# Modulated layer: two gated FFNs around a convolution and bidirectional delta-rule mixer

A Trainium2 kernel in Tile, and a series of changes to it. Each change is traced through the code, then its result is given.

The kernel keeps the activation as `[P, KT, T]` and runs a gated FFN, a mixer and a second gated FFN, each on an RMS-normalised, modulated copy `uh`, `ul` split into high and low parts for three-term matmuls. In the mixer, `build` prepares a head (short convolutions, transposes, decay matrices, `nl` and `at`), `invert` and `merge` invert the triangular blocks of a pair of heads, and `scan` walks the four chunks in both directions and writes the gated result into `yb`. A four-trip loop computes the convolution branch and stores it in the DRAM tile `yad`; the `mg` block then reads `yad` and `yb` and forms the new `h`. Matmuls run on the tensor engine into PSUM banks, with the scalar, vector and GpSimd engines around them. Semaphores are generated from tracked overlaps between tiles, and each tag's slots are handed out at first writes in code order.

## The inputs

The reference program's inputs, by name, type and shape:

~~~text
x: float32 [1, 512, 1024]
c: float32 [1, 1024]
w_ada: float32 [1, 1024, 9216]
b_ada: float32 [1, 9216]
norm_ffn1: float32 [1, 1024]
w_ffn1_up: float32 [1, 1024, 5632]
w_ffn1_down: float32 [1, 2816, 1024]
norm_mix: float32 [1, 1024]
w_in: float32 [1, 1024, 7712]
conv_a: float32 [1, 3, 512]
conv_dn: float32 [1, 5, 3072]
a_log_fwd: float32 [1, 8]
dt_bias_fwd: float32 [1, 8]
a_log_bwd: float32 [1, 8]
dt_bias_bwd: float32 [1, 8]
dn_norm: float32 [1, 128]
w_a_out: float32 [1, 512, 1024]
w_b_out: float32 [1, 1024, 1024]
w_out: float32 [1, 1024, 1024]
norm_ffn2: float32 [1, 1024]
w_ffn2_up: float32 [1, 1024, 5632]
w_ffn2_down: float32 [1, 2816, 1024]
norm_final: float32 [1024]
~~~

## The kernel

This version passes the check below.

~~~python
from contextlib import ExitStack
import concourse.bass as bass
import concourse.tile as tile
from concourse import mybir
from concourse._compat import with_exitstack
F32 = mybir.dt.float32
F32R = mybir.dt.float32r
I32 = mybir.dt.int32
ACT = mybir.ActivationFunctionType
ALU = mybir.AluOpType
AX = mybir.AxisListType
PSUM = bass.MemoryType.PSUM
DRAM = bass.MemoryType.DRAM
P = 128
T = 512
D = 1024
KT = D // P
FF = 2816
FT = FF // P
NC = T // P
H = 8
EPS = 1e-6
WOFF = 1000
@with_exitstack
def tile_layer(
    ctx: ExitStack,
    tc: tile.TileContext,
    xT,
    cT,
    w_ada,
    b_ada,
    norms,
    dnn,
    w1u,
    w1d,
    w_in,
    w_ba,
    cva,
    cvd,
    hp,
    w_ao,
    w_bo,
    w_o,
    w2u,
    w2d,
    out,
):
    nc = tc.nc
    pe, act, dve, pool = nc.tensor, nc.scalar, nc.vector, nc.gpsimd
    def open_pool(stack, name, bufs=1, **kw):
        return stack.enter_context(tc.tile_pool(name=name, bufs=bufs, **kw))
    const = open_pool(ctx, "const")
    wraw = open_pool(ctx, "wraw", bufs=4)
    wsp = open_pool(ctx, "wsp", bufs=2)
    upool = open_pool(ctx, "upool")
    big = open_pool(ctx, "big")
    sm = {}
    psum = open_pool(ctx, "psum", bufs=3, space=PSUM)
    psx = open_pool(ctx, "psx", bufs=1, space=PSUM)
    psum_ch = open_pool(ctx, "psum_ch", bufs=3, space=PSUM)
    def bank(tag="acc", pool_=None):
        return (pool_ or psum).tile([P, 512], F32, tag=tag, name=tag)
    ones = const.tile([P, P], F32, name="ones")
    pool.memset(ones[:], 1.0)
    ident = const.tile([P, P], F32, name="ident")
    pool.affine_select(out=ident[:], in_=ones[:], pattern=[[-1, P]], compare_op=ALU.is_equal,
                       fill=0.0, base=0, channel_multiplier=1)
    tri = const.tile([P, 2, P], F32, name="tri")
    pool.affine_select(out=tri[:, 0, :], in_=ones[:], pattern=[[1, P]], compare_op=ALU.is_ge,
                       fill=0.0, base=0, channel_multiplier=-1)
    pool.affine_select(out=tri[:, 1, :], in_=ones[:], pattern=[[-1, P]], compare_op=ALU.is_ge,
                       fill=0.0, base=0, channel_multiplier=1)
    mhalf = const.tile([P, 32], F32, name="mhalf")
    pool.memset(mhalf[:], -0.5)
    c_sb = const.tile([P, KT], F32, name="c_sb")
    nc.sync.dma_start(c_sb[:], cT)
    b_sb = const.tile([P, 72], F32, name="b_sb")
    nc.scalar.dma_start(b_sb[:], b_ada)
    nw = const.tile([P, 4, KT], F32, name="nw")
    nc.scalar.dma_start(nw[:], norms)
    dn_w = const.tile([P, 1], F32, name="dn_w")
    nc.scalar.dma_start(dn_w[:], dnn)
    cva_sb = const.tile([P, 4, 3], F32, name="cva_sb")
    nc.scalar.dma_start(cva_sb[:], cva)
    cvd_sb = const.tile([P, 24, 5], F32, name="cvd_sb")
    nc.scalar.dma_start(cvd_sb[:], cvd)
    hp_sb = const.tile([P, 2, 16], F32, name="hp_sb")
    nc.scalar.dma_start(hp_sb[:], hp.unsqueeze(0).to_broadcast([P, 2, 16]))
    h = big.tile([P, KT, T], F32, tag="big", name="h")
    nc.sync.dma_start(h[:, 0:4, :], xT[:, 0:4, :])
    nc.scalar.dma_start(h[:, 4:8, :], xT[:, 4:8, :])
    cs = const.tile([P, KT], F32, name="cs")
    act.activation(out=cs[:], in_=c_sb[:], func=ACT.Silu)
    mod = const.tile([P, 72], F32, name="mod")
    ga = const.tile([P, 3, KT], F32, name="ga")
    def ada_block(n):
        acc = sm["p"].tile([P, 512], F32, tag="t", name="ada")
        for q in range(4):
            raw = wraw.tile([P, 2, 512], F32, tag="raw", name="raw")
            nc.sync.dma_start(raw[:], w_ada[n, q])
            for i in range(2):
                k = 2 * q + i
                if k == 0:
                    dve.tensor_scalar(out=acc[:], in0=raw[:, i, :], scalar1=cs[:, 0:1], scalar2=None,
                                      op0=ALU.mult)
                else:
                    dve.scalar_tensor_tensor(out=acc[:], in0=raw[:, i, :], scalar=cs[:, k : k + 1],
                                             in1=acc[:], op0=ALU.mult, op1=ALU.add)
        ps = bank("tp", psx)
        for i in range(4):
            pe.matmul(ps[:, i : i + 1], acc[:, i * P : (i + 1) * P], ones[:, 0:1], start=True, stop=True)
        dve.tensor_tensor(out=mod[:, 4 * n : 4 * n + 4], in0=ps[:, 0:4], in1=b_sb[:, 4 * n : 4 * n + 4],
                          op=ALU.add)
    def mod_scale(i):
        dve.scalar_tensor_tensor(out=ga[:, i, :], in0=mod[:, 24 * i + 8 : 24 * i + 16], scalar=1.0,
                                 in1=nw[:, i, :], op0=ALU.add, op1=ALU.mult)
    def mod_gate(i):
        dve.tensor_scalar(out=mod[:, 24 * i + 16 : 24 * i + 24], in0=mod[:, 24 * i + 16 : 24 * i + 24],
                          scalar1=0.5, scalar2=None, op0=ALU.mult)
    def weight(src, nk, eng=None):
        with tc.high_priority(WOFF):
            raw = wraw.tile([P, nk, P], F32, tag="raw", name="raw")
            (eng or nc.sync).dma_start(raw[:], src)
            hi = wsp.tile([P, nk, P], F32R, tag="hi", name="hi")
            act.copy(hi[:], raw[:])
            lo = wsp.tile([P, nk, P], F32R, tag="lo", name="lo")
            dve.tensor_sub(lo[:], raw[:], hi[:].bitcast(F32))
        return hi, lo
    def product(ps, w, rhs, k0, nk, first, last):
        (wh, wl), (rh, rl) = w, rhs
        for k in range(nk):
            a, b = first and k == 0, last and k == nk - 1
            pe.matmul(ps[:], wh[:, k, :], rl[:, k0 + k, :], start=a, stop=False)
            pe.matmul(ps[:], wh[:, k, :], rh[:, k0 + k, :], start=False, stop=False)
            pe.matmul(ps[:], wl[:, k, :], rh[:, k0 + k, :], start=False, stop=b)
    def split(hi, lo, src):
        act.copy(hi, src)
        dve.tensor_sub(lo, src, hi.bitcast(F32))
    def square_in(ssum, hk, k):
        if k == 0:
            act.activation(out=ssum[:], in_=hk, func=ACT.Square)
        else:
            sq = sm["p"].tile([P, T], F32, tag="sq", name="sq")
            act.activation(out=sq[:], in_=hk, func=ACT.Square)
            dve.tensor_add(ssum[:], ssum[:], sq[:])
    def rstd_bcast(ssum):
        ps = bank("tp", psx)
        for i in range(NC):
            pe.matmul(ps[:, i : i + 1], ssum[:, i * P : (i + 1) * P], ones[:, 0:1], start=True, stop=True)
        ms = sm["p"].tile([P, NC], F32, tag="ms", name="ms")
        dve.tensor_scalar(out=ms[:], in0=ps[:, 0:NC], scalar1=1.0 / D, scalar2=EPS, op0=ALU.mult,
                          op1=ALU.add)
        rs = sm["p"].tile([P, NC], F32, tag="rs", name="rs")
        pool.tensor_tensor(out=rs[:], in0=ms[:], in1=mhalf[:, 0:NC], op=ALU.pow)
        diag = sm["p"].tile([P, NC, P], F32, tag="sq", name="diag")
        for i in range(NC):
            dve.tensor_scalar(out=diag[:, i, :], in0=ident[:], scalar1=rs[:, i : i + 1], scalar2=None,
                              op0=ALU.mult)
        bc = bank("tp", psx)
        pe.matmul(bc[:], ones[:], diag[:].rearrange("p a b -> p (a b)"), start=True, stop=True)
        return bc
    def modulated(h, ssum, i):
        uh = upool.tile([P, KT, T], F32R, tag="uh", name="uh")
        ul = upool.tile([P, KT, T], F32R, tag="ul", name="ul")
        bc = rstd_bcast(ssum)
        for k in range(KT):
            t = sm["p"].tile([P, T], F32, tag="t", name="t")
            sh = mod[:, 24 * i + k : 24 * i + k + 1]
            dve.scalar_tensor_tensor(out=t[:], in0=h[:, k, :], scalar=ga[:, i, k : k + 1], in1=bc[:],
                                     op0=ALU.mult, op1=ALU.mult)
            act.activation(out=uh[:, k, :], in_=t[:], func=ACT.Identity, bias=sh)
            dve.scalar_tensor_tensor(out=ul[:, k, :], in0=t[:], scalar=sh, in1=uh[:, k, :].bitcast(F32),
                                     op0=ALU.add, op1=ALU.subtract)
        return uh, ul
    def ffn(st, u, h, wu, wd, gate0, ssum, hook=None):
        gp = open_pool(st, "gp")
        tp = open_pool(st, "ftp", bufs=2)
        gh = gp.tile([P, FT, T], F32R, name="gh")
        gl = gp.tile([P, FT, T], F32R, name="gl")
        for j in range(FT):
            ps = []
            for s in range(2):
                w = weight(wu[2 * j + s], KT)
                ps.append(bank())
                product(ps[-1], w, u, 0, KT, True, True)
            if hook:
                hook(j)
            sa = tp.tile([P, T], F32, tag="sa", name="sa")
            act.activation(out=sa[:], in_=ps[0][:], func=ACT.Silu)
            dve.tensor_mul(sa[:], sa[:], ps[1][:])
            split(gh[:, j, :], gl[:, j, :], sa[:])
        for m in range(KT):
            ps = bank()
            for k0, nk in ((0, 8), (8, 8), (16, 6)):
                w = weight(wd[m, :, k0 : k0 + nk, :], nk)
                product(ps, w, (gh, gl), k0, nk, k0 == 0, k0 == 16)
            dve.scalar_tensor_tensor(out=h[:, m, :], in0=ps[:], scalar=mod[:, gate0 + m : gate0 + m + 1],
                                     in1=h[:, m, :], op0=ALU.mult, op1=ALU.add)
            square_in(ssum, h[:, m, :], m)
    def mixer(st, u, h, ssum):
        uh, ul = u
        dnc = open_pool(st, "dnc")
        scr = open_pool(st, "scr", bufs=2, space=DRAM)
        hsave = scr.tile([P, KT, T], F32, tag="hsave", name="hsave")
        nc.scalar.dma_start(hsave[:], h[:])
        yb = big.tile([P, H, T], F32, tag="big", name="yb")
        yad = scr.tile([P, 4, T], F32, tag="yad", name="yad")
        def project(i):
            ps = bank()
            product(ps, weight(w_in[i], KT), u, 0, KT, True, True)
            return ps
        with ExitStack() as dd:
            beta = dnc.tile([P, NC, 16], F32, name="beta")
            G = dnc.tile([P, 2, NC, H], F32, name="G")
            eG = dnc.tile([P, 2, NC, H], F32, name="eG")
            dt = open_pool(dd, "dt")
            raw = dt.tile([P, KT, 32], F32, tag="bar", name="bar")
            nc.sync.dma_start(raw[:], w_ba)
            bhi = dt.tile([P, KT, 32], F32R, tag="bah", name="bah")
            blo = dt.tile([P, KT, 32], F32R, tag="bal", name="bal")
            split(bhi[:], blo[:], raw[:])
            ps = bank()
            for k in range(KT):
                pe.matmul(ps[0:32, :], bhi[:, k, :], ul[:, k, :], start=k == 0, stop=False)
                pe.matmul(ps[0:32, :], bhi[:, k, :], uh[:, k, :], start=False, stop=False)
                pe.matmul(ps[0:32, :], blo[:, k, :], uh[:, k, :], start=False, stop=k == KT - 1)
            bat = dt.tile([32, T], F32, tag="bat", name="bat")
            act.copy(bat[:], ps[0:32, :])
            ps = bank("tp", psx)
            for c in range(NC):
                pe.transpose(ps[:, 32 * c : 32 * c + 32], bat[:, P * c : P * c + P], ident[0:32, 0:32])
            tb = ps[:, 0 : 32 * NC].rearrange("p (c x) -> p c x", c=NC)
            act.activation(out=beta[:], in_=tb[:, :, 0:16], func=ACT.Sigmoid)
            x = dt.tile([P, NC, 16], F32, tag="spx", name="spx")
            dve.tensor_tensor(out=x[:], in0=tb[:, :, 16:32],
                              in1=hp_sb[:, 1, :].unsqueeze(1).to_broadcast([P, NC, 16]), op=ALU.add)
            nea = dt.tile([P, 16], F32, tag="nea", name="nea")
            act.activation(out=nea[:], in_=hp_sb[:, 0, :], func=ACT.Exp)
            e = dt.tile([P, NC, 16], F32, tag="spe", name="spe")
            act.activation(out=e[:], in_=x[:], func=ACT.Abs)
            act.activation(out=e[:], in_=e[:], func=ACT.Exp, scale=-1.0)
            s = dt.tile([P, NC, 16], F32, tag="sps", name="sps")
            dve.tensor_scalar(out=s[:], in0=e[:], scalar1=2.0, scalar2=None, op0=ALU.add)
            dve.reciprocal(s[:], s[:])
            dve.tensor_mul(s[:], s[:], e[:])
            s2 = dt.tile([P, NC, 16], F32, tag="sp2", name="sp2")
            dve.tensor_mul(s2[:], s[:], s[:])
            dve.tensor_scalar(out=e[:], in0=s2[:], scalar1=1.0 / 17, scalar2=None, op0=ALU.mult)
            for n in (15, 13, 11, 9, 7, 5, 3):
                dve.scalar_tensor_tensor(out=e[:], in0=e[:], scalar=1.0 / n, in1=s2[:], op0=ALU.add,
                                         op1=ALU.mult)
            dve.scalar_tensor_tensor(out=e[:], in0=e[:], scalar=1.0, in1=s[:], op0=ALU.add, op1=ALU.mult)
            dve.tensor_scalar(out=x[:], in0=x[:], scalar1=0.0, scalar2=None, op0=ALU.max)
            dve.scalar_tensor_tensor(out=x[:], in0=e[:], scalar=2.0, in1=x[:], op0=ALU.mult, op1=ALU.add)
            g = dt.tile([P, 2, NC, H], F32, tag="g", name="g")
            for d in range(2):
                dve.scalar_tensor_tensor(
                    out=g[:, d], in0=x[:, :, d * H : d * H + H], scalar=-1.0,
                    in1=nea[:, d * H : d * H + H].unsqueeze(1).to_broadcast([P, NC, H]),
                    op0=ALU.mult, op1=ALU.mult)
            ps = bank("tp", psx)
            for d in range(2):
                pe.matmul(ps[:, 32 * d : 32 * d + 32], tri[:, d, :], g[:, d].rearrange("p c h -> p (c h)"),
                          start=True, stop=True)
            act.copy(G[:].rearrange("p d c h -> p (d c h)"), ps[:, 0:64])
            act.activation(out=eG[:], in_=G[:], func=ACT.Exp)
            ps = bank("tp", psx)
            pe.transpose(ps[0:64, 0:P], G[:].rearrange("p d c h -> p (d c h)"), ident[:])
            gt = dt.tile([64, P], F32, tag="gt", name="gt")
            act.copy(gt[:], ps[0:64, 0:P])
            grow = scr.tile([2 * NC, H, P], F32, tag="grow", name="grow")
            nc.sync.dma_start(grow[:].rearrange("a h p -> (a h) p"), gt[:])
        with ExitStack() as dn:
            cp = open_pool(dn, "cp", bufs=2)
            slot = open_pool(dn, "slot", bufs=4)
            wk = open_pool(dn, "wk", bufs=2)
            one = open_pool(dn, "one", bufs=1)
            t64 = [[one.tile([P, 8, 64], F32, name=f"t64_{z}") for z in range(2)]]
            fin = [one.tile([P, 8, P], F32, name=f"fin{i}") for i in range(2)]
            for i in range(2):
                pool.memset(t64[0][i][:], 0.0)
                pool.memset(fin[i][:], 0.0)
            def short_conv(i):
                ps = project(12 + i)
                pre = cp.tile([P, T + 4], F32, tag="pre", name="pre")
                pool.memset(pre[:, 0:2], 0.0)
                pool.memset(pre[:, T + 2 : T + 4], 0.0)
                act.copy(pre[:, 2 : T + 2], ps[:])
                acc = cp.tile([P, T], F32, tag="cacc", name="cacc")
                act.activation(out=acc[:], in_=pre[:, 0:T], func=ACT.Copy, scale=cvd_sb[:, i, 0:1])
                for w in range(1, 5):
                    dve.scalar_tensor_tensor(out=acc[:], in0=pre[:, w : w + T], scalar=cvd_sb[:, i, w : w + 1],
                                             in1=acc[:], op0=ALU.mult, op1=ALU.add)
                return acc
            def build(hd):
                s = {}
                cq = short_conv(hd)
                ck = short_conv(8 + hd)
                cv = short_conv(16 + hd)
                qT = wk.tile([P, T], F32, tag="qT", bufs=1, name="qT")
                act.activation(out=qT[:], in_=cq[:], func=ACT.Silu)
                kT = s["kT"] = slot.tile([P, T], F32, tag="kT", name="kT")
                act.activation(out=kT[:], in_=ck[:], func=ACT.Silu)
                vT = wk.tile([P, T], F32, tag="vT", bufs=1, name="vT")
                act.activation(out=vT[:], in_=cv[:], func=ACT.Silu)
                Gb = wk.tile([P, 8, P], F32, tag="Gb", bufs=1, name="Gb")
                nc.sync.dma_start(Gb[:], grow[:, hd, :].unsqueeze(0).to_broadcast([P, 8, P]))
                ss = slot.tile([P, 2, NC], F32, tag="ss", name="ss")
                junk = one.tile([P, P], F32, tag="junk", name="junk")
                def tok(src, dst, sq):
                    ps = bank("tp", psx)
                    for c in range(NC):
                        pe.transpose(ps[:, c * P : c * P + P], src[:, c * P : c * P + P], ident[:])
                    if dst is not None:
                        act.copy(dst[:].rearrange("p c x -> p (c x)"), ps[:])
                    if sq is not None:
                        for c in range(NC):
                            act.activation(out=junk[:], in_=ps[:, c * P : c * P + P], func=ACT.Square,
                                           accum_out=ss[:, sq, c : c + 1])
                kt = s["kt"] = slot.tile([P, NC, P], F32, tag="kt", name="kt")
                tok(kT, kt, 0)
                vt = s["vt"] = slot.tile([P, NC, P], F32, tag="vt", name="vt")
                tok(vT, vt, None)
                tok(qT, None, 1)
                st_ = s["st"] = slot.tile([P, 8, 8], F32, tag="st", name="st")
                dve.tensor_scalar(out=ss[:], in0=ss[:], scalar1=EPS, scalar2=None, op0=ALU.add)
                s["ssq"] = ss
                pool.tensor_tensor(out=st_[:, 0, 0:NC], in0=ss[:, 0], in1=mhalf[:, 0:NC], op=ALU.pow)
                rk = st_[:, 0, 0:NC]
                dve.tensor_mul(st_[:, 1, 0:NC], ss[:, 0], rk)
                rk2 = st_[:, 0, NC : 2 * NC]
                dve.tensor_mul(rk2, rk, rk)
                ns, sb, nr, wj, el = (st_[:, 2], st_[:, 3, 0:NC], st_[:, 4], st_[:, 5], st_[:, 6])
                brk = st_[:, 1, NC : 2 * NC]
                s.update(rk=rk, rki=st_[:, 1, 0:NC], ns=ns, sb=sb, nr=nr, wj=wj, el=el, brk=brk)
                for d in range(2):
                    dve.scalar_tensor_tensor(out=ns[:, d * NC : d * NC + NC], in0=beta[:, :, d * H + hd],
                                             scalar=-1.0, in1=rk2, op0=ALU.mult, op1=ALU.mult)
                    dve.scalar_tensor_tensor(out=nr[:, d * NC : d * NC + NC], in0=eG[:, d, :, hd],
                                             scalar=-1.0, in1=rk, op0=ALU.mult, op1=ALU.mult)
                dve.tensor_scalar(out=sb, in0=ns[:, NC : 2 * NC], scalar1=-1.0, scalar2=None, op0=ALU.mult)
                dve.tensor_mul(brk, beta[:, :, hd], rk)
                for d in range(2):
                    last = (P - 1, 0)[d]
                    dve.tensor_sub(wj[:, d * NC : d * NC + NC], Gb[:, d * NC : d * NC + NC, last],
                                   G[:, d, :, hd])
                    dve.tensor_copy(el[:, d * NC : d * NC + NC], Gb[:, d * NC : d * NC + NC, last])
                act.activation(out=wj, in_=wj, func=ACT.Exp)
                act.activation(out=el, in_=el, func=ACT.Exp)
                dve.tensor_mul(wj[:, NC : 2 * NC], wj[:, NC : 2 * NC], sb)
                E = []
                for d, lim, scale in ((0, ALU.max, -1.0), (1, ALU.min, 1.0), (0, ALU.min, 1.0)):
                    m = wk.tile([P, NC, P], F32, tag="E", bufs=3, name="E")
                    for c in range(NC):
                        dve.tensor_scalar(out=m[:, c, :], in0=Gb[:, d * NC + c, :],
                                          scalar1=G[:, d, c, hd : hd + 1], scalar2=0.0, op0=ALU.subtract,
                                          op1=lim)
                    act.activation(out=m[:], in_=m[:], func=ACT.Exp, scale=scale)
                    E.append(m)
                e1, eb, e2 = E
                pool.affine_select(out=eb[:], in_=eb[:], pattern=[[0, NC], [-1, P]], compare_op=ALU.is_ge,
                                   fill=0.0, base=0, channel_multiplier=1)
                pool.affine_select(out=e2[:], in_=e2[:], pattern=[[0, NC], [1, P]], compare_op=ALU.is_ge,
                                   fill=0.0, base=0, channel_multiplier=-1)
                act.activation(out=Gb[:], in_=Gb[:], func=ACT.Exp)
                qs = s["qs"] = slot.tile([P, 2, T], F32, tag="qs", name="qs")
                pool.tensor_tensor(out=qs[:], in0=Gb[:].rearrange("p (d c) x -> p d (c x)", d=2),
                                   in1=qT[:].unsqueeze(1).to_broadcast([P, 2, T]), op=ALU.mult)
                nl = s["nl"] = slot.tile([P, 2, NC, P], F32, tag="nl", bufs=2, name="nl")
                at = s["at"] = slot.tile([P, 2, NC, P], F32, tag="at", name="at")
                for c2 in range(2):
                    ps = bank("kq", psx)
                    pk = ps[:].rearrange("p (c z x) -> p c z x", c=2, z=2)
                    for i in range(2):
                        c = 2 * c2 + i
                        sl = slice(c * P, c * P + P)
                        pe.matmul(pk[:, i, 0, :], kT[:, sl], kT[:, sl], start=True, stop=True)
                        pe.matmul(pk[:, i, 1, :], kT[:, sl], qT[:, sl], start=True, stop=True)
                    for i in range(2):
                        c = 2 * c2 + i
                        for d, m in ((0, e1), (1, eb)):
                            dve.scalar_tensor_tensor(out=nl[:, d, c, :], in0=pk[:, i, 0, :],
                                                     scalar=ns[:, d * NC + c : d * NC + c + 1],
                                                     in1=m[:, c, :], op0=ALU.mult, op1=ALU.mult)
                    for d, m in ((0, e2), (1, eb)):
                        dve.tensor_tensor(out=at[:, d, 2 * c2 : 2 * c2 + 2, :], in0=pk[:, :, 1, :],
                                          in1=m[:, 2 * c2 : 2 * c2 + 2, :], op=ALU.mult)
                return s
            def invert(heads):
                nb = 32 * len(heads)
                dl = scr.tile([2, P, 8, P], F32, tag="dl", name="dl")
                for i, s in enumerate(heads):
                    nc.sync.dma_start(dl[i], s["nl"][:].rearrange("p d c x -> p (d c) x"))
                A = one.tile([nb, 32, 32], F32, tag="A", name="A")
                for i in range(len(heads)):
                    for b in range(4):
                        lo = 32 * i + 8 * b
                        src = dl[i, 32 * b : 32 * b + 32, :, 32 * b : 32 * b + 32]
                        nc.sync.dma_start(A[lo : lo + 8], src.rearrange("r n x -> n r x"))
                pool.affine_select(out=A[:], in_=A[:], pattern=[[1, 32], [-1, 32]], compare_op=ALU.is_gt,
                                   fill=0.0, base=0, channel_multiplier=0)
                dve.memset(A[:].rearrange("p a b -> p (a b)")[:, 0 : 32 * 32 : 33], 1.0)
                for j in range(1, 31):
                    n = 31 - j
                    tmp = one.tile([nb, 240], F32, tag="tmp", name="tmp")
                    tv = tmp[:, 0 : n * j].rearrange("p (n j) -> p n j", n=n)
                    dve.tensor_tensor(out=tv, in0=A[:, j + 1 : 32, j : j + 1].to_broadcast([nb, n, j]),
                                      in1=A[:, j : j + 1, 0:j].to_broadcast([nb, n, j]), op=ALU.mult)
                    dve.tensor_tensor(out=A[:, j + 1 : 32, 0:j], in0=A[:, j + 1 : 32, 0:j], in1=tv,
                                      op=ALU.add)
                AT = one.tile([nb, 32, 32], F32, tag="AT", name="AT")
                act.copy(AT[:], A[:].rearrange("p a b -> p b a"))
                da = scr.tile([2, P, 32, 32], F32, tag="da", name="da")
                nc.sync.dma_start(da[0, 0:nb], A[:])
                nc.scalar.dma_start(da[1, 0:nb], AT[:])
                for i, s in enumerate(heads):
                    for z in range(2):
                        for b in range(4):
                            lo = 32 * i + 8 * b
                            co = 32 * (b % 2)
                            (nc.sync, nc.scalar)[z].dma_start(
                                t64[0][z][32 * b : 32 * b + 32, :, co : co + 32],
                                da[z, lo : lo + 8].rearrange("n r x -> r n x"))
                    merge(s, t64[0], fin[i])
            def merge(s, tt, f):
                th, tht = tt
                nl = s["nl"][:].rearrange("p d c x -> p (d c) x")
                ps = bank("tp", psx)
                w = one.tile([P, 8, 32], F32, tag="w", name="w")
                for b in range(2):
                    a0, d0 = 64 * b, 64 * b + 32
                    for n in range(8):
                        pe.matmul(ps[a0 : a0 + 32, 32 * n : 32 * n + 32], nl[d0 : d0 + 32, n, a0 : a0 + 32],
                                  tht[d0 : d0 + 32, n, 32:64], start=True, stop=True)
                    act.copy(w[a0 : a0 + 32].rearrange("p a b -> p (a b)"), ps[a0 : a0 + 32, 0:256])
                ps = bank("tp", psx)
                for b in range(2):
                    a0, d0 = 64 * b, 64 * b + 32
                    for n in range(8):
                        pe.matmul(ps[a0 : a0 + 32, 32 * n : 32 * n + 32], th[a0 : a0 + 32, n, 0:32],
                                  w[a0 : a0 + 32, n, :], start=True, stop=True)
                        pe.matmul(ps[d0 : d0 + 32, 32 * n : 32 * n + 32], w[a0 : a0 + 32, n, :],
                                  th[a0 : a0 + 32, n, 0:32], start=True, stop=True)
                    act.copy(tht[a0 : a0 + 32, :, 32:64],
                             ps[a0 : a0 + 32, 0:256].rearrange("p (a b) -> p a b", a=8))
                    act.copy(th[d0 : d0 + 32, :, 0:32],
                             ps[d0 : d0 + 32, 0:256].rearrange("p (a b) -> p a b", a=8))
                w2 = one.tile([64, 8, 64], F32, tag="AT", name="w2")
                ps = bank("tp", psx)
                for n in range(8):
                    pe.matmul(ps[0:64, 64 * n : 64 * n + 64], nl[64:128, n, 0:64], tht[64:128, n, :],
                              start=True, stop=True)
                act.copy(w2[:].rearrange("p a b -> p (a b)"), ps[0:64, :])
                ps = bank("tp", psx)
                for c in range(NC):
                    pe.matmul(ps[0:64, 64 * c : 64 * c + 64], th[0:64, c, :], w2[:, c, :], start=True, stop=True)
                    pe.matmul(ps[64:128, 64 * c : 64 * c + 64], w2[:, NC + c, :], th[0:64, NC + c, :],
                              start=True, stop=True)
                pv = ps[:, 0:256].rearrange("p (a b) -> p a b", a=NC)
                def sc(x, lo):
                    return x[lo : lo + 64].unsqueeze(2).to_broadcast([64, NC, 64])
                brk, rki = s["brk"], s["rki"]
                pool.tensor_tensor(out=f[0:64, 0:NC, 0:64], in0=tht[0:64, 0:NC, :], in1=sc(brk, 0), op=ALU.mult)
                pool.tensor_tensor(out=f[64:128, 0:NC, 64:128], in0=tht[64:128, 0:NC, :], in1=sc(brk, 64),
                                   op=ALU.mult)
                dve.tensor_tensor(out=f[0:64, 0:NC, 64:128], in0=pv[0:64], in1=sc(brk, 0), op=ALU.mult)
                pool.tensor_tensor(out=f[0:64, NC:8, 0:64], in0=th[0:64, NC:8, :], in1=sc(rki, 0), op=ALU.mult)
                pool.tensor_tensor(out=f[64:128, NC:8, 64:128], in0=th[64:128, NC:8, :], in1=sc(rki, 64),
                                   op=ALU.mult)
                dve.tensor_tensor(out=f[64:128, NC:8, 0:64], in0=pv[64:128], in1=sc(rki, 64), op=ALU.mult)
                s["f"] = f
            def scan(hd, s):
                kT, kt, vt, qs, at, f = (s[n] for n in ("kT", "kt", "vt", "qs", "at", "f"))
                ys, Ss = [{}, {}], [{}, {}]
                for step in range(NC):
                    for d in range(2):
                        c = step if d == 0 else NC - 1 - step
                        n = d * NC + c
                        S = Ss[d].get(c)
                        r = vt[:, c, :]
                        if S is not None:
                            ps = bank("ch", chp)
                            pe.matmul(ps[:, 0:P], kT[:, c * P : c * P + P], S[:], start=True, stop=True)
                            rt = wk.tile([P, P], F32, tag="r", name="r")
                            dve.scalar_tensor_tensor(out=rt[:], in0=ps[:, 0:P], scalar=s["nr"][:, n : n + 1],
                                                     in1=r, op0=ALU.mult, op1=ALU.add)
                            r = rt[:]
                        ps = bank("ch", chp)
                        pe.matmul(ps[:, 0:P], f[:, n, :], r, start=True, stop=True)
                        y = ys[d][c] = wk.tile([P, P], F32, tag="y", bufs=8, name="y")
                        if d == 0:
                            act.copy(y[:], ps[:, 0:P])
                        else:
                            act.activation(out=y[:], in_=ps[:, 0:P], func=ACT.Copy, scale=s["sb"][:, c : c + 1])
                        if step < NC - 1:
                            yw = wk.tile([P, P], F32, tag="yw", name="yw")
                            dve.tensor_scalar(out=yw[:], in0=ps[:, 0:P], scalar1=s["wj"][:, n : n + 1],
                                              scalar2=None, op0=ALU.mult)
                            ps = bank("ch", chp)
                            pe.matmul(ps[:, 0:P], kt[:, c, :], yw[:], start=True, stop=True)
                            Sn = Ss[d][c + (1 if d == 0 else -1)] = wk.tile([P, P], F32, tag="S", bufs=6, name="S")
                            if S is None:
                                act.copy(Sn[:], ps[:, 0:P])
                            else:
                                dve.scalar_tensor_tensor(out=Sn[:], in0=S[:], scalar=s["el"][:, n : n + 1],
                                                         in1=ps[:, 0:P], op0=ALU.mult, op1=ALU.add)
                po = bank("kq", psx)
                for c in range(NC):
                    parts = []
                    for d in range(2):
                        if c in Ss[d]:
                            parts.append((qs[:, d, c * P : c * P + P], Ss[d][c][:]))
                        parts.append((at[:, d, c, :], ys[d][c][:]))
                    for i, (a, b) in enumerate(parts):
                        pe.matmul(po[:, c * P : c * P + P], a, b, start=i == 0, stop=i == len(parts) - 1)
                rr = wk.tile([P, 2, NC], F32, tag="rr", name="rr")
                junk = one.tile([P, P], F32, tag="junk", name="junk")
                for c in range(NC):
                    act.activation(out=junk[:], in_=po[:, c * P : c * P + P], func=ACT.Square,
                                   accum_out=rr[:, 0, c : c + 1])
                dve.tensor_scalar(out=rr[:, 1], in0=s["ssq"][:, 1], scalar1=EPS * P, scalar2=None, op0=ALU.mult)
                dve.scalar_tensor_tensor(out=rr[:, 0], in0=rr[:, 0], scalar=1.0 / P, in1=rr[:, 1], op0=ALU.mult,
                                         op1=ALU.add)
                pool.tensor_tensor(out=rr[:, 1], in0=rr[:, 0], in1=mhalf[:, 0:NC], op=ALU.pow)
                on = wk.tile([P, NC, P], F32, tag="on", bufs=1, name="on")
                for c in range(NC):
                    dve.tensor_scalar(out=on[:, c, :], in0=po[:, c * P : c * P + P], scalar1=rr[:, 1, c : c + 1],
                                      scalar2=None, op0=ALU.mult)
                pz = project(36 + hd)
                act.activation(out=yb[:, hd, :], in_=pz[:], func=ACT.Silu)
                ps = bank("tp", psx)
                for c in range(NC):
                    pe.transpose(ps[:, c * P : c * P + P], on[:, c, :], ident[:])
                dve.scalar_tensor_tensor(out=yb[:, hd, :], in0=ps[:], scalar=dn_w[:, 0:1], in1=yb[:, hd, :],
                                         op0=ALU.mult, op1=ALU.mult)
            chp = psum_ch
            prev = None
            for pair in range(4):
                heads = [(hd, build(hd)) for hd in (2 * pair, 2 * pair + 1)]
                invert([s for _, s in heads])
                for hd, s in heads:
                    scan(hd, s)
            for i in range(4):
                pv, pc = project(8 + i), project(4 + i)
                t = cp.tile([P, T + 2], F32, tag="pre", name="prea")
                pool.memset(t[:, 0:1], 0.0)
                pool.memset(t[:, T + 1 : T + 2], 0.0)
                acc = cp.tile([P, T], F32, tag="cacc", name="acca")
                act.copy(acc[:], pv[:])
                dve.tensor_mul(t[:, 1 : T + 1], pc[:], acc[:])
                act.activation(out=acc[:], in_=t[:, 0:T], func=ACT.Copy, scale=cva_sb[:, i, 0:1])
                for w in range(1, 3):
                    dve.scalar_tensor_tensor(out=acc[:], in0=t[:, w : w + T], scalar=cva_sb[:, i, w : w + 1],
                                             in1=acc[:], op0=ALU.mult, op1=ALU.add)
                pb = project(i)
                dve.tensor_mul(acc[:], pb[:], acc[:])
                nc.scalar.dma_start(yad[:, i, :], acc[:])
        with ExitStack() as mg:
            sm["p"] = open_pool(mg, "small2", bufs=2)
            mp = open_pool(mg, "mp")
            mw = open_pool(mg, "mw", bufs=2)
            yah = mp.tile([P, 4, T], F32R, name="yah")
            yal = mp.tile([P, 4, T], F32R, name="yal")
            ybh = mp.tile([P, H, T], F32R, name="ybh")
            ybl = mp.tile([P, H, T], F32R, name="ybl")
            mh = mp.tile([P, KT, T], F32R, name="mh")
            ml = mp.tile([P, KT, T], F32R, name="ml")
            for i in range(4):
                ya = mw.tile([P, T], F32, tag="hm", name="ya")
                nc.scalar.dma_start(ya[:], yad[:, i, :])
                split(yah[:, i, :], yal[:, i, :], ya[:])
            for i in range(H):
                split(ybh[:, i, :], ybl[:, i, :], yb[:, i, :])
            h = big.tile([P, KT, T], F32, tag="big", name="h2")
            for m in range(KT):
                pg = project(44 + m)
                sa = mw.tile([P, T], F32, tag="sa", name="msa")
                act.activation(out=sa[:], in_=pg[:], func=ACT.Sigmoid)
                pa = bank()
                product(pa, weight(w_ao[m], 4), (yah, yal), 0, 4, True, True)
                dve.tensor_mul(sa[:], sa[:], pa[:])
                pg = project(52 + m)
                sb = mw.tile([P, T], F32, tag="sb", name="msb")
                act.activation(out=sb[:], in_=pg[:], func=ACT.Sigmoid)
                pb = bank()
                product(pb, weight(w_bo[m], KT), (ybh, ybl), 0, KT, True, True)
                dve.tensor_mul(sb[:], sb[:], pb[:])
                dve.tensor_add(sa[:], sa[:], sb[:])
                split(mh[:, m, :], ml[:, m, :], sa[:])
            for m in range(KT):
                hm = mw.tile([P, T], F32, tag="hm", name="hm")
                nc.scalar.dma_start(hm[:], hsave[:, m, :])
                ps = bank()
                product(ps, weight(w_o[m], KT), (mh, ml), 0, KT, True, True)
                dve.scalar_tensor_tensor(out=h[:, m, :], in0=ps[:], scalar=mod[:, 40 + m : 41 + m], in1=hm[:],
                                         op0=ALU.mult, op1=ALU.add)
                square_in(ssum, h[:, m, :], m)
        return h
    ssum = const.tile([P, T], F32, name="ssum")
    first = ExitStack()
    sm["p"] = open_pool(first, "small", bufs=2)
    for k in range(KT):
        square_in(ssum, h[:, k, :], k)
    for n in (2, 3, 0, 1):
        ada_block(n)
    mod_scale(0)
    u = modulated(h, ssum, 0)
    rest = [4, 5, 8, 9, 6, 7, 10, 11, 14, 15, 12, 13, 16, 17]
    def hook(j):
        if j < len(rest):
            ada_block(rest[j])
        if j == len(rest):
            mod_gate(0)
            mod_scale(1)
            mod_scale(2)
            mod_gate(2)
    with ExitStack() as st:
        ffn(st, u, h, w1u, w1d, 16, ssum, hook)
    u = modulated(h, ssum, 1)
    first.close()
    with ExitStack() as st:
        h = mixer(st, u, h, ssum)
    sm["p"] = open_pool(ctx, "small3", bufs=2)
    u = modulated(h, ssum, 2)
    with ExitStack() as st:
        ffn(st, u, h, w2u, w2d, 64, ssum)
    bc = rstd_bcast(ssum)
    for k in range(KT):
        y = sm["p"].tile([P, T], F32, tag="t", name="y")
        dve.scalar_tensor_tensor(out=y[:], in0=h[:, k, :], scalar=nw[:, 3, k : k + 1], in1=bc[:],
                                 op0=ALU.mult, op1=ALU.mult)
        nc.sync.dma_start(out[:, k, :], y[:])
def _layout(i):
    import numpy as np
    def a(name):
        return np.asarray(i[name])
    def cols(v):
        return v.reshape(-1, P).T
    def tiles(w):
        k, n = w.shape
        return w.reshape(k // P, P, n // P, P).transpose(2, 1, 0, 3)
    def up(w):
        t = tiles(w)
        return np.stack([t[:FT], t[FT:]], axis=1).reshape(2 * FT, P, KT, P)
    w_in = a("w_in")[0]
    ba = w_in[:, 5632:5664]
    w_in = np.concatenate([w_in[:, :5632], w_in[:, 5664:]], axis=1)
    hp = np.stack([np.concatenate([a("a_log_fwd")[0], a("a_log_bwd")[0]]),
                   np.concatenate([a("dt_bias_fwd")[0], a("dt_bias_bwd")[0]])])
    arrays = {
        "xT": a("x")[0].T.reshape(KT, P, T).transpose(1, 0, 2),
        "cT": cols(a("c")[0]),
        "w_ada": a("w_ada")[0].reshape(4, 2, P, 18, 512).transpose(3, 0, 2, 1, 4),
        "b_ada": cols(a("b_ada")[0]),
        "norms": np.stack([cols(a(n).reshape(-1)) for n in ("norm_ffn1", "norm_mix", "norm_ffn2", "norm_final")],
                          axis=1),
        "dnn": cols(a("dn_norm")[0]),
        "w1u": up(a("w_ffn1_up")[0]),
        "w1d": tiles(a("w_ffn1_down")[0]),
        "w_in": tiles(w_in),
        "w_ba": ba.reshape(KT, P, 32).transpose(1, 0, 2),
        "cva": a("conv_a")[0].reshape(3, 4, P).transpose(2, 1, 0),
        "cvd": a("conv_dn")[0].reshape(5, 24, P).transpose(2, 1, 0),
        "hp": hp,
        "w_ao": tiles(a("w_a_out")[0]),
        "w_bo": tiles(a("w_b_out")[0]),
        "w_o": tiles(a("w_out")[0]),
        "w2u": up(a("w_ffn2_up")[0]),
        "w2d": tiles(a("w_ffn2_down")[0]),
    }
    return {k: np.ascontiguousarray(v) for k, v in arrays.items()}
def kernel(**inputs):
    import numpy as np
    import concourse.bacc as bacc
    from concourse.bass_utils import run_bass_kernel_spmd
    arrays = _layout(inputs)
    nc = bacc.Bacc("TRN2", target_bir_lowering=False, num_devices=1)
    aps = [
        nc.dram_tensor(k, v.shape, mybir.dt.from_np(v.dtype), kind="ExternalInput").ap()
        for k, v in arrays.items()
    ]
    out = nc.dram_tensor("out", (P, KT, T), F32, kind="ExternalOutput").ap()
    with tile.TileContext(nc) as tc:
        tile_layer(tc, *aps, out)
    r = run_bass_kernel_spmd(nc, [arrays], core_ids=[0])
    o = np.asarray(r.results[0]["out"])
    return np.ascontiguousarray(o.transpose(2, 1, 0).reshape(1, T, D))
~~~

## The check

Each version is built for the chip and then run in the instruction-level simulator with its race detector on. The run must end, and the outputs must be finite and agree with the reference within bounds. A version can fail by a data race (a PSUM bank conflict among them), a semaphore race, a deadlock, NaN or inf, wrong values, a read of memory that it has not written, or a refusal by the build. The simulator fills memory that was never written with NaN and refuses most reads of bytes that still belong to an earlier tile. Tile gives a tile its slot at its first write; tiles of one tag take their slots in the order in which the code first writes them, while other ready work may be reordered; a deadlock over slots is found when the kernel is built.

## Change 1, to the kernel above

~~~diff
--- before.py
+++ after.py
@@ -481,24 +481,24 @@
                         if S is not None:
                             ps = bank("ch", chp)
                             pe.matmul(ps[:, 0:P], kT[:, c * P : c * P + P], S[:], start=True, stop=True)
-                            rt = wk.tile([P, P], F32, tag="r", name="r")
+                            rt = wk.tile([P, P], F32, tag="r", bufs=4, name="r")
                             dve.scalar_tensor_tensor(out=rt[:], in0=ps[:, 0:P], scalar=s["nr"][:, n : n + 1],
                                                      in1=r, op0=ALU.mult, op1=ALU.add)
                             r = rt[:]
                         ps = bank("ch", chp)
                         pe.matmul(ps[:, 0:P], f[:, n, :], r, start=True, stop=True)
-                        y = ys[d][c] = wk.tile([P, P], F32, tag="y", bufs=8, name="y")
+                        y = ys[d][c] = wk.tile([P, P], F32, tag="y", bufs=16, name="y")
                         if d == 0:
                             act.copy(y[:], ps[:, 0:P])
                         else:
                             act.activation(out=y[:], in_=ps[:, 0:P], func=ACT.Copy, scale=s["sb"][:, c : c + 1])
                         if step < NC - 1:
-                            yw = wk.tile([P, P], F32, tag="yw", name="yw")
+                            yw = wk.tile([P, P], F32, tag="yw", bufs=4, name="yw")
                             dve.tensor_scalar(out=yw[:], in0=ps[:, 0:P], scalar1=s["wj"][:, n : n + 1],
                                               scalar2=None, op0=ALU.mult)
                             ps = bank("ch", chp)
                             pe.matmul(ps[:, 0:P], kt[:, c, :], yw[:], start=True, stop=True)
-                            Sn = Ss[d][c + (1 if d == 0 else -1)] = wk.tile([P, P], F32, tag="S", bufs=6, name="S")
+                            Sn = Ss[d][c + (1 if d == 0 else -1)] = wk.tile([P, P], F32, tag="S", bufs=12, name="S")
                             if S is None:
                                 act.copy(Sn[:], ps[:, 0:P])
                             else:
~~~

The change raises the slot counts of four tags of `wk` used in `scan`: `r` and `yw` to 4, `y` to 16 and `S` to 12. Two things are to be checked: whether the larger `wk` fits in SBUF beside the other pools open at that point, and whether each `y` and `S` tile keeps its slot until its last reader in `scan`.

A `[P, P]` F32 tile takes 512 bytes per partition. The change adds 2 slots of `r`, 8 of `y`, 2 of `yw` and 6 of `S`, which is 18 slots or 9 KiB, and brings `wk` from about 25.1 to 34.1 KiB.

Also open at that point are `const` (about 5.7 KiB), `wraw` 16, `wsp` 16, `upool` 32, `big` 16, `dnc` 0.75, `cp` about 8.1 and `slot` about 65.1, together 159.6 KiB. With `wk` the sum is 193.7. The Trainium skill's SBUF page leaves about 208 KiB per partition after the descriptor scratch, so some 14.3 KiB remain. The pool `one`, opened next, needs 4 for `t64`, 8 for `fin`, 0.5 for `junk`, 4 for `A`, 0.9 for `tmp`, 4 for `AT` and 1 for `w`: 22.4 KiB. It does not fit, and the build refuses it.

The slots themselves are no fault: one scan writes 8 `y` and 6 `S` tiles before `po` reads them, within 16 and 12.

Verdict: the build refuses it.

Result: the version was refused by the build.

~~~text
ValueError: Not enough space for pool "one" with 22.4375 kb per partition, max_allocated=0 in MemoryType.SB. There was 14.1875 kb per partition left
  Pool allocated at kernel.py:51
  line 684, in kernel: tile_layer(tc, *aps, out)
~~~

## Change 2, to the kernel above

~~~diff
--- before.py
+++ after.py
@@ -292,11 +292,13 @@
                     dve.scalar_tensor_tensor(out=acc[:], in0=pre[:, w : w + T], scalar=cvd_sb[:, i, w : w + 1],
                                              in1=acc[:], op0=ALU.mult, op1=ALU.add)
                 return acc
-            def build(hd):
-                s = {}
+            def build(hd, s):
                 cq = short_conv(hd)
+                yield
                 ck = short_conv(8 + hd)
+                yield
                 cv = short_conv(16 + hd)
+                yield
                 qT = wk.tile([P, T], F32, tag="qT", bufs=1, name="qT")
                 act.activation(out=qT[:], in_=cq[:], func=ACT.Silu)
                 kT = s["kT"] = slot.tile([P, T], F32, tag="kT", name="kT")
@@ -305,6 +307,7 @@
                 act.activation(out=vT[:], in_=cv[:], func=ACT.Silu)
                 Gb = wk.tile([P, 8, P], F32, tag="Gb", bufs=1, name="Gb")
                 nc.sync.dma_start(Gb[:], grow[:, hd, :].unsqueeze(0).to_broadcast([P, 8, P]))
+                yield
                 ss = slot.tile([P, 2, NC], F32, tag="ss", name="ss")
                 junk = one.tile([P, P], F32, tag="junk", name="junk")
                 def tok(src, dst, sq):
@@ -322,6 +325,7 @@
                 vt = s["vt"] = slot.tile([P, NC, P], F32, tag="vt", name="vt")
                 tok(vT, vt, None)
                 tok(qT, None, 1)
+                yield
                 st_ = s["st"] = slot.tile([P, 8, 8], F32, tag="st", name="st")
                 dve.tensor_scalar(out=ss[:], in0=ss[:], scalar1=EPS, scalar2=None, op0=ALU.add)
                 s["ssq"] = ss
@@ -348,6 +352,7 @@
                 act.activation(out=wj, in_=wj, func=ACT.Exp)
                 act.activation(out=el, in_=el, func=ACT.Exp)
                 dve.tensor_mul(wj[:, NC : 2 * NC], wj[:, NC : 2 * NC], sb)
+                yield
                 E = []
                 for d, lim, scale in ((0, ALU.max, -1.0), (1, ALU.min, 1.0), (0, ALU.min, 1.0)):
                     m = wk.tile([P, NC, P], F32, tag="E", bufs=3, name="E")
@@ -366,6 +371,7 @@
                 qs = s["qs"] = slot.tile([P, 2, T], F32, tag="qs", name="qs")
                 pool.tensor_tensor(out=qs[:], in0=Gb[:].rearrange("p (d c) x -> p d (c x)", d=2),
                                    in1=qT[:].unsqueeze(1).to_broadcast([P, 2, T]), op=ALU.mult)
+                yield
                 nl = s["nl"] = slot.tile([P, 2, NC, P], F32, tag="nl", bufs=2, name="nl")
                 at = s["at"] = slot.tile([P, 2, NC, P], F32, tag="at", name="at")
                 for c2 in range(2):
@@ -385,7 +391,7 @@
                     for d, m in ((0, e2), (1, eb)):
                         dve.tensor_tensor(out=at[:, d, 2 * c2 : 2 * c2 + 2, :], in0=pk[:, :, 1, :],
                                           in1=m[:, 2 * c2 : 2 * c2 + 2, :], op=ALU.mult)
-                return s
+                    yield
             def invert(heads):
                 nb = 32 * len(heads)
                 dl = scr.tile([2, P, 8, P], F32, tag="dl", name="dl")
@@ -413,7 +419,9 @@
                 da = scr.tile([2, P, 32, 32], F32, tag="da", name="da")
                 nc.sync.dma_start(da[0, 0:nb], A[:])
                 nc.scalar.dma_start(da[1, 0:nb], AT[:])
-                for i, s in enumerate(heads):
+                return da
+            def place(i, s, da):
+                if True:
                     for z in range(2):
                         for b in range(4):
                             lo = 32 * i + 8 * b
@@ -504,6 +512,7 @@
                             else:
                                 dve.scalar_tensor_tensor(out=Sn[:], in0=S[:], scalar=s["el"][:, n : n + 1],
                                                          in1=ps[:, 0:P], op0=ALU.mult, op1=ALU.add)
+                    yield
                 po = bank("kq", psx)
                 for c in range(NC):
                     parts = []
@@ -534,13 +543,10 @@
                 dve.scalar_tensor_tensor(out=yb[:, hd, :], in0=ps[:], scalar=dn_w[:, 0:1], in1=yb[:, hd, :],
                                          op0=ALU.mult, op1=ALU.mult)
             chp = psum_ch
-            prev = None
-            for pair in range(4):
-                heads = [(hd, build(hd)) for hd in (2 * pair, 2 * pair + 1)]
-                invert([s for _, s in heads])
-                for hd, s in heads:
-                    scan(hd, s)
-            for i in range(4):
+            def zgate(hd):
+                pz = project(36 + hd)
+                act.activation(out=yb[:, hd, :], in_=pz[:], func=ACT.Silu)
+            def branch_a(i):
                 pv, pc = project(8 + i), project(4 + i)
                 t = cp.tile([P, T + 2], F32, tag="pre", name="prea")
                 pool.memset(t[:, 0:1], 0.0)
@@ -548,6 +554,7 @@
                 acc = cp.tile([P, T], F32, tag="cacc", name="acca")
                 act.copy(acc[:], pv[:])
                 dve.tensor_mul(t[:, 1 : T + 1], pc[:], acc[:])
+                yield
                 act.activation(out=acc[:], in_=t[:, 0:T], func=ACT.Copy, scale=cva_sb[:, i, 0:1])
                 for w in range(1, 3):
                     dve.scalar_tensor_tensor(out=acc[:], in0=t[:, w : w + T], scalar=cva_sb[:, i, w : w + 1],
@@ -555,6 +562,37 @@
                 pb = project(i)
                 dve.tensor_mul(acc[:], pb[:], acc[:])
                 nc.scalar.dma_start(yad[:, i, :], acc[:])
+                yield
+            def weave(*gens):
+                gens = list(gens)
+                while gens:
+                    for g in list(gens):
+                        if next(g, gens) is gens:
+                            gens.remove(g)
+            def chain(*gens):
+                for g in gens:
+                    yield from g
+            def emit(hd):
+                zgate(hd)
+                yield
+            S = [{} for _ in range(H)]
+            weave(build(0, S[0]))
+            weave(build(1, S[1]))
+            for pair in range(4):
+                a, b = 2 * pair, 2 * pair + 1
+                da = invert([S[a], S[b]])
+                zgate(a)
+                if pair < 3:
+                    weave(build(a + 2, S[a + 2]))
+                else:
+                    weave(branch_a(0), branch_a(1))
+                zgate(b)
+                place(0, S[a], da)
+                place(1, S[b], da)
+                if pair < 3:
+                    weave(chain(scan(a, S[a]), scan(b, S[b])), build(b + 2, S[b + 2]))
+                else:
+                    weave(chain(scan(a, S[a]), scan(b, S[b])), chain(branch_a(2), branch_a(3)))
         with ExitStack() as mg:
             sm["p"] = open_pool(mg, "small2", bufs=2)
             mp = open_pool(mg, "mp")
~~~

The change makes `build`, `scan` and `branch_a` generators, splits `place` off `invert`, adds `zgate`, and drives them with `weave`, building the next pair's heads around the current pair's merges and scans. Two things are to be checked: whether the two `nl` slots suffice when `build(a + 2)` is written before `place(0, S[a], da)`, and whether each head's product in `yb` follows both gate writes.

When `build(a + 2, S[a + 2])` is written, both `nl` slots belong to heads `a` and `b`, and the merge matmuls that free head `a`'s slot come later, in `place(0, S[a], da)`. The first `nl` write of head `a + 2` therefore waits, holding the `kq` bank. `place` needs `da`, `t64`, `fin`, `w`, the `AT` slot and `tp` banks. The three earlier `tp` banks of that build belong to `tok`, which does not touch `nl`. So the merge is ready and is scheduled past the waiting write. Head `b + 2` is built after `place(1, S[b], da)`. Two slots suffice.

`chain` writes all of `scan(a)`, its `po` included, before `scan(b)` starts, so 8 `y` and 6 `S` slots serve one scan at a time.

`zgate(a)` and `zgate(b)` are called before the scans, and `scan` repeats the Silu into `yb[:, hd, :]` above its product. The tracked overlap orders Silu, Silu, product. `branch_a` runs for 0 to 3, so `yad` is complete.

Verdict: it passes the check.

Result: the version passed the check.

## Change 3, on top of change 2

~~~diff
--- before.py
+++ after.py
@@ -522,6 +522,7 @@
                         parts.append((at[:, d, c, :], ys[d][c][:]))
                     for i, (a, b) in enumerate(parts):
                         pe.matmul(po[:, c * P : c * P + P], a, b, start=i == 0, stop=i == len(parts) - 1)
+                yield
                 rr = wk.tile([P, 2, NC], F32, tag="rr", name="rr")
                 junk = one.tile([P, P], F32, tag="junk", name="junk")
                 for c in range(NC):
@@ -535,8 +536,7 @@
                 for c in range(NC):
                     dve.tensor_scalar(out=on[:, c, :], in0=po[:, c * P : c * P + P], scalar1=rr[:, 1, c : c + 1],
                                       scalar2=None, op0=ALU.mult)
-                pz = project(36 + hd)
-                act.activation(out=yb[:, hd, :], in_=pz[:], func=ACT.Silu)
+                yield
                 ps = bank("tp", psx)
                 for c in range(NC):
                     pe.transpose(ps[:, c * P : c * P + P], on[:, c, :], ident[:])
@@ -590,9 +590,9 @@
                 place(0, S[a], da)
                 place(1, S[b], da)
                 if pair < 3:
-                    weave(chain(scan(a, S[a]), scan(b, S[b])), build(b + 2, S[b + 2]))
+                    weave(scan(a, S[a]), scan(b, S[b]), build(b + 2, S[b + 2]))
                 else:
-                    weave(chain(scan(a, S[a]), scan(b, S[b])), chain(branch_a(2), branch_a(3)))
+                    weave(scan(a, S[a]), scan(b, S[b]), chain(branch_a(2), branch_a(3)))
         with ExitStack() as mg:
             sm["p"] = open_pool(mg, "small2", bufs=2)
             mp = open_pool(mg, "mp")
~~~

The change weaves the two scans of a pair with each other instead of chaining them, adds two yields to `scan`, and removes its gate projection, leaving that to `zgate`. Two things are to be checked: whether `zgate` has written a head's part of `yb` before the product in `scan` reads it, and whether the `y` and `S` slots suffice for two scans open together.

`zgate(a)` and `zgate(b)` are called before each pair's `weave` of the two scans, so both Silus are written into `yb` ahead of either scan's product on `yb[:, hd, :]`, and the tracked overlap keeps that order. The gate holds.

`S` has 6 slots, and a scan writes 2 `S` tiles in each of steps 0 to 2. `weave` advances both scans one step a round. Round one hands 2 to head `a` and 2 to head `b`; round two hands head `a` 2 more. The seventh tile, head `b`'s in step 1, finds the tag full.

All six await `po` matmuls. The second matmul of head `a`'s `po` reads `Ss[1][0]`, the tag's tenth tile, from step 2; later matmuls into that bank stay behind it, and head `b`'s `po` waits for the single `kq` slot. The tenth tile cannot precede the seventh, the seventh needs a slot that only `po` frees, and `po` needs the tenth: a deadlock. `y` is short too, 16 tiles on 8 slots, but its eight last through round two.

Verdict: it deadlocks.

Result: the version deadlocked.

~~~text
DeadlockException: Deadlock detected!
Tile qT_4735 (needed by I-4736, InstActivation from kernel.py::303) is waiting for a slot of tag 'qT' (without tag= or offset=, a tile's tag is its name) of pool 'wk' (bufs=1); all of that tag's slots are held by qT_4299.
Tile cacc_4729 (needed by I-4730, InstActivation from kernel.py::290) is waiting for a slot of tag 'cacc' (without tag= or offset=, a tile's tag is its name) of pool 'cp' (bufs=2); all of that tag's slots are held by cacc_4647, cacc_4688.
Tile pre_5219 (needed by I-5220, InstMemset from kernel.py::286) is waiting for a slot of tag 'pre' (without tag= or offset=, a tile's tag is its name) of pool 'cp' (bufs=2); all of that tag's slots are held by pre_4725, pre_5122.
[cut]
~~~
